# A change to a kernel

A Trainium2 kernel in raw Bass. Each change is traced through the code before it is run; then its result is given, and at the end why.

## The inputs

From the reference program:

~~~python
D_MODEL = 1024
BATCH = 1
SEQ = 256
DEPTH = 2
CHUNK = 64
N_A_LAYERS = max(1, DEPTH // 2)
N_B_LAYERS = DEPTH - N_A_LAYERS
N_HEADS = 16
HEAD_DIM = D_MODEL // N_HEADS
Q_BLOCK = 128
CONV_K = 31
N_EXPERTS = 16
N_GROUPS = 4
EXPERTS_PER_GROUP = N_EXPERTS // N_GROUPS
TOP_K = 2
D_EXPERT = D_MODEL
MOE_BLOCK = 256
ALPHA = (2.0 * DEPTH) ** 0.25
BETA = (8.0 * DEPTH) ** -0.25
LN_EPS = 1e-5
kernel_name = "yoco_conformer_fox_grouped_moe_deepnorm"
_drawn_inputs = setup_inputs
def setup_inputs(seed: int = 0) -> dict:
    key = jax.random.key(seed)
    ks = jax.random.split(key, 32)
    D, H, F, E = D_MODEL, N_HEADS, D_EXPERT, N_EXPERTS
    f32 = jnp.float32
    def nrm(i, shape, scale):
        return jax.random.normal(ks[i], shape, f32) * scale
    w_kvf = jnp.concatenate([
        nrm(20, (D, D), D ** -0.5),
        nrm(21, (D, D), BETA * D ** -0.5),
        nrm(22, (D, H), 0.1 * D ** -0.5)], axis=1)
    return {
        "x": nrm(0, (BATCH, SEQ, D), 1.0),
        "c": nrm(1, (BATCH, D), 1.0),
        "w_ada": nrm(2, (DEPTH, D, 6 * D), 0.1 * D ** -0.5),
        "b_ada": nrm(3, (DEPTH, 6 * D), 0.01),
        "ln_mix_g": 1.0 + nrm(4, (DEPTH, D), 0.02),
        "ln_mix_b": nrm(5, (DEPTH, D), 0.02),
        "ln_ffn_g": 1.0 + nrm(6, (DEPTH, D), 0.02),
        "ln_ffn_b": nrm(7, (DEPTH, D), 0.02),
        "w_pw1": nrm(8, (N_A_LAYERS, D, 2 * D), D ** -0.5),
        "b_pw1": nrm(9, (N_A_LAYERS, 2 * D), 0.01),
        "w_dw": nrm(10, (N_A_LAYERS, CONV_K, 1, D), CONV_K ** -0.5),
        "b_dw": nrm(11, (N_A_LAYERS, D), 0.01),
        "conv_ln_g": 1.0 + nrm(12, (N_A_LAYERS, D), 0.02),
        "conv_ln_b": nrm(13, (N_A_LAYERS, D), 0.02),
        "w_pw2": nrm(14, (N_A_LAYERS, D, D), BETA * D ** -0.5),
        "b_pw2": nrm(15, (N_A_LAYERS, D), 0.01),
        "w_ada_kv": nrm(16, (D, 2 * D), 0.1 * D ** -0.5),
        "b_ada_kv": nrm(17, (2 * D,), 0.01),
        "w_kvf": w_kvf,
        "b_f": 1.0 + 4.0 * jax.random.uniform(ks[23], (H,), f32),
        "w_q": nrm(24, (N_B_LAYERS, D, D), D ** -0.5),
        "w_o": nrm(25, (N_B_LAYERS, D, D), BETA * D ** -0.5),
        "router_w": nrm(26, (D, E), D ** -0.5),
        "router_b": nrm(27, (E,), 0.01),
        "w_gate": nrm(28, (DEPTH, E, D, F), D ** -0.5),
        "w_up": nrm(29, (DEPTH, E, D, F), D ** -0.5),
        "w_down": nrm(30, (DEPTH, E, F, D), BETA * F ** -0.5),
    }
def setup_inputs(seed=0):
    import zlib
    import numpy as np
    out = dict(_drawn_inputs(seed))
    spreads = {}
    factors = {'b_pw1': 3.617, 'conv_ln_g': 3.615, 'b_ada_kv': 4.046}
    for name, (base, spread) in spreads.items():
        noise = np.random.default_rng([zlib.crc32(name.encode()), seed]).standard_normal(out[name].shape)
        drawn = base * np.exp(spread * noise) if base else spread * noise
        out[name] = __import__('jax').numpy.asarray(drawn.astype(out[name].dtype))
    for name, factor in factors.items():
        out[name] = (out[name] * factor).astype(out[name].dtype)
    return out
~~~

## The kernel

This version passes the check below. Parts that the changes do not touch are left out, as marked.

~~~python
import collections
import math
from contextlib import ExitStack
import concourse.bass as bass
from concourse import mybir
F32 = mybir.dt.float32
I32 = mybir.dt.int32
ALU = mybir.AluOpType
ACT = mybir.ActivationFunctionType
AX = mybir.AxisListType
P = 128
BANK = 512
SLOTS = 32
# ... lines 14 to 17 left out
def trunk_kernel(nc, x, c, w_ada, b_ada, ln_mix_g, ln_mix_b, ln_ffn_g, ln_ffn_b,
# ... lines 19 to 21 left out
    DEPTH, E, D, F = w_gate.shape
    SEQ = x.shape[1]
    TAPS = w_dw.shape[1]
    HEADS = b_f.shape[0]
    HD = D // HEADS
    GROUPS, PER = 4, 4
    TT = SEQ // P
    KD = D // P
# ... lines 30 to 33 left out
    assert (D, F, TT, HD, E, DEPTH) == (1024, 1024, 2, 64, GROUPS * PER, 2)
    QUART = D // STRIPS
# ... lines 36 to 59 left out
    home, earlier, visit, opens = [], [], [], {}
    waiting, last_in, visits = collections.deque(range(RING)), {}, collections.Counter()
    for i in range(LOADS):
        l = next((l for l, first in enumerate((L_MOE0, L_MOE1)) if first <= i < first + 6 * E), None)
        if l is not None and i == (L_MOE0, L_MOE1)[l] + RING:
            for s in range(RING, RING + EXTRA):
                waiting.appendleft(s)
                opens[i + s - RING] = l
# ... lines 68 to 72 left out
        earlier.append(None if i in opens else last_in.get(s))
# ... lines 74 to 76 left out
    def frees(index):
        experts = sum(min(max(index + 1 - first, 0), 6 * E) for first in (L_MOE0, L_MOE1))
        of_expert = any(first <= index < first + 6 * E for first in (L_MOE0, L_MOE1))
        return of_expert, experts if of_expert else index + 1 - experts
# ... lines 81 to 98 left out
    with ctx:
        def sb(name, shape, dt=F32):
            return ctx.enter_context(nc.sbuf_tensor(name, shape, dt))
        def sem(name):
            return ctx.enter_context(nc.semaphore(name))
        def slot(index):
            return ring[:, home[index], :] if home[index] < RING else spare
# ... lines 106 to 108 left out
        work = sb("work", [P, 7168 + KD * SEQ])
        hT = work[:, 7168:7168 + KD * SEQ].rearrange("p (k t) -> p k t", k=KD)
# ... lines 111 to 116 left out
        rw = sb("rw", [P, KD, E])
# ... lines 118 to 120 left out
        ident = sb("ident", [P, P])
        before = sb("before", [P, P])
        upto = sb("upto", [P, P])
        ones = sb("ones", [P, P])
        ones_d = sb("ones_d", [P, P])
        lane = sb("lane", [P, 32])
        cmask2 = sb("cmask2", [P, 2, P])
        slots = sb("slots", [P, SLOTS])
# ... lines 129 to 146 stand in the diff
        r_s = sb("r_s", [P, TT])
        r_n = sb("r_n", [P, E])
        r_start = sb("r_start", [P, E])
        place = [sb(f"place{i}", [P, TT]) for i in range(2)]
        late = [sb(f"late{i}", [P, TT]) for i in range(2)]
        share = [sb(f"share{i}", [P, TT]) for i in range(2)]
        blocks_i = sb("blocks_i", [1, E], I32)
        at = [0]
        def part(n, **kw):
            a = work[:, at[0]:at[0] + n]
            at[0] += n
            return a.rearrange(kw["to"], **{k: v for k, v in kw.items() if k != "to"}) if kw else a
        Xg = part(QUART)
        XT = part(QUART, to="p (c s) -> p c s", c=NC)
        hh = part(QUART)
        MOST = SEQ // SLOTS
        hhT_all = part(MOST * QUART)
        hhT = part(QUART, to="p (c s) -> p c s", c=NC)
        yb = part(QUART)
        G = part(TT * SLOTS, to="p (t s) -> p t s", t=TT)
        GW = [part(TT * P, to="p (t r s) -> p t r s", t=TT, r=STRIPS) for _ in range(2)]
        GWT = part(SEQ)
        r_over = part(E * SEQ // SLOTS, to="p (e m) -> p e m", e=E)
# ... lines 170 to 175 stand in the diff
        U = part(KD * (SEQ + PAD + 1), to="p (k t) -> p k t", k=KD)
        CV = part(KD * SEQ, to="p (k t) -> p k t", k=KD)
        colrows = part(D)
        brow = part(D)
        SG = part(2 * SEQ, to="p (b t) -> p b t", b=2)
        crstd = part(SEQ)
        taps4 = CV[:, KD - 1, :].rearrange("p (g k m) -> p g k m", g=4, k=KD)
        at[0] = 0
        KT = part(KD * SEQ, to="p (k t) -> p k t", k=KD)
        QT = part(KD * SEQ, to="p (k t) -> p k t", k=KD)
        V = part(TT * D, to="p (t d) -> p t d", t=TT)
        fz = part(SEQ)
        fe = part(SEQ)
        fl = part(SEQ)
        nfc = part(SEQ)
# ... lines 191 to 193 left out
        at[0] = 3 * KD * SEQ
        ltok = part(TT * HEADS, to="p (t h) -> p t h", t=TT)
        rmax, nmax, rsum, rinv = (part(2 * HEADS, to="p (i s) -> p i s", i=PAIRS) for _ in range(4))
        PRT = [hflat[:, 4 * 3 * P:5 * 3 * P], part(3 * P)]
# ... lines 198 to 200 left out
        PS = ctx.enter_context(nc.psum_tensor("PS", [P, 8, BANK], F32))
        B_GATE, B_UP, B_Y, B_M = 4, 5, 6, 7
# ... lines 203 to 210 left out
        consts = sem("consts")
# ... lines 212 to 244 left out
        cen_ready = sem("cen_ready")
        sq_ready = sem("sq_ready")
        var_done = sem("var_done")
        csd_ready = sem("csd_ready")
        cnorm_ready = sem("cnorm_ready")
        z_ready = sem("z_ready")
        y_ready = sem("y_ready")
# ... lines 252 to 257 stand in the diff
        sel_ready = sem("sel_ready")
        pos_done = sem("pos_done")
        routed = sem("routed")
        G_built = sem("G_built")
        GW_built = sem("GW_built")
        X_summed = sem("X_summed")
        X_copied = sem("X_copied")
        X_turned = sem("X_turned")
# ... lines 266 to 316 left out
                     ("conv", (1, 2), (20, 0), 6), ("u", 4), ("conv", (1, 2), (26, 6), 5),
                     ("conv", (2, 3), (11, 0), 4), ("u", 5), ("conv", (2, 3), (15, 4), 9), ("u", 6),
                     ("conv", (2, 3), (24, 13), 7), ("conv", (3, 4), (20, 0), 2), ("u", 7),
                     ("conv", (3, 4), (22, 2), 9), ("conv", (4,), (11,), 20))
        SHIFTS = 7
        def shifted(n):
            tile = hT[:, :, :].rearrange("p k t -> p (k t)")
            return tile[:, (n % SHIFTS) * SHIFTED:(n % SHIFTS + 1) * SHIFTED]
# ... lines 325 to 331 stand in the diff
        ROWS = 16 * 4
        SPREADS0 = 10
        COUNTED, WEIGHED = 4, 7
        block = ctx.enter_context(nc.Block())
        @block.sync
# ... lines 337 to 343 stand in the diff
                where = slot(index)
                if len(source.shape) == 3:
                    where = where.rearrange("p (k f) -> p k f", k=source.shape[1])
                else:
                    where = where.rearrange("p (q c f) -> p q c f", q=source.shape[1], c=NC)
                sp.dma_start(where, source).then_inc(landed[home[index]], 16)
            def load_wide(index, w):
                for j in range(ADA_G):
                    load(index + j, w[j])
            def load_pair(index, w):
                for h in range(2):
                    load(index + h, w[h])
            def load_experts(index, l):
                for e in range(E):
                    for m, w in enumerate((gate_h, up_h, down_h)):
                        for h in range(2):
                            load(index + 6 * e + 2 * m + h, w[l * E + e, h])
            sp.dma_start(cact[:, :], c.rearrange("o (p k) -> (o p) k", p=P)).then_inc(c_in, 16)
# ... lines 362 to 377 left out
        def _(pool):
# ... lines 379 to 381 left out
            pool.memset(ident[:, :], 0.0).then_inc(consts, 1)
            pool.memset(before[:, :], 1.0).then_inc(consts, 1)
            pool.memset(upto[:, :], 1.0).then_inc(consts, 1)
            pool.memset(cmask2[:, :, :], 0.0).then_inc(consts, 1)
            pool.memset(ones[:, :], 1.0).then_inc(consts, 1)
            pool.memset(ones_d[:, :], 1.0 / D).then_inc(consts, 1)
            pool.memset(plus1[:, :], 1.0).then_inc(consts, 1)
            pool.memset(eps[:, :], LN_EPS).then_inc(consts, 1)
            slots_i = hflat[:, 0:SLOTS].bitcast(I32)
            pool.iota(slots_i, [[1, SLOTS]], base=1, channel_multiplier=0).then_inc(consts, 1)
# ... lines 392 to 400 stand in the diff
            pool.affine_select(out=before[:, :], in_=before[:, :], compare_op=ALU.is_gt, fill=0.0, base=0,
                               pattern=[[1, P]], channel_multiplier=-1).then_inc(consts, 1)
            pool.affine_select(out=upto[:, :], in_=upto[:, :], compare_op=ALU.is_ge, fill=0.0, base=0,
                               pattern=[[1, P]], channel_multiplier=-1).then_inc(consts, 1)
            pool.affine_select(out=cmask2[:, 1, :], in_=cmask2[:, 1, :], compare_op=ALU.is_ge, fill=MASKED, base=0,
                               pattern=[[-1, P]], channel_multiplier=1).then_inc(consts, 1)
            pool.tensor_copy(slots[:, :], slots_i).then_inc(consts, 1)
# ... lines 408 to 413 stand in the diff
            pool.memset(plus1[0:64, 0:1], 0.0).then_inc(consts, 1)
            pool.wait_ge(consts, CONSTS - 5)
            pool.memset(plus1[64:P, 1:2], 0.0).then_inc(consts, 1)
            pool.wait_ge(consts, CONSTS - 4)
            for s in range(4):
                pool.tensor_copy(lane[32 * s:32 * s + 32, :], ident[32 * s:32 * s + 32, 32 * s:32 * s + 32]).then_inc(consts, 1)
            pool.wait_ge(consts, CONSTS)
            for h in range(2):
                pool.dma_start(rw[:, KH * h:KH * (h + 1), :],
                              router_w[HALF * h:HALF * (h + 1), :].rearrange("(p k) e -> p k e", p=P)).then_inc(router_in, 16)
            pool.dma_start(rbias[:, :], router_b.rearrange("(o e) -> o e", o=1).to_broadcast([P, E])).then_inc(router_in, 16)
# ... lines 425 to 430 left out
            for i, f in enumerate(CONV_PE):
                if i >= 2:
                    pool.wait_ge(shift_used, 4 * (i - 1))
                for q in range(4):
                    last = pool.tensor_tensor(stacks(i)[:, q], lane[:, :].unsqueeze(1).to_broadcast([P, FOURS, 32]),
                                              taps4[:, q, f, :].unsqueeze(2).to_broadcast([P, FOURS, 32]), ALU.mult)
# ... lines 437 to 454 left out
        def _(act):
# ... lines 456 to 463 left out
            for r, w in ((0, w_dw[0, :, 0, :]), (ROW_BA, b_pw1.rearrange("o (r d) -> (o r) d", r=2)), (ROW_BDW, b_dw),
                         (ROW_LNG, conv_ln_g), (ROW_LNB, conv_ln_b)):
                act.dma_start(colrows[r:r + w.shape[0], :], w).then_inc(colrows_in, 16)
# ... lines 467 to 474 left out
            def copy_hT():
                for b in (0, 2):
                    act.wait_ge(h_turned, 4 * turned[0] + b + 1)
                    act.activation(hT[:, 2 * b:2 * b + 2, :], PS[:, b, :].rearrange("p (k t) -> p k t", k=2),
                                   ACT.Copy).then_inc(hT_copied, 1)
                turned[0] += 1
            norms = [0]
            def layer_norm_root():
# ... lines 483 to 487 left out
                for t in range(TT):
# ... lines 489 to 491 left out
                        else:
                            y, dst = PS[:, 2 * t:2 * t + 2, :].rearrange("p b n -> p (b n)"), hs[:, t, :]
                    else:
                        y, dst = PS[:, 2 * t:2 * t + 2, :].rearrange("p b n -> p (b n)"), hs[:, t, :]
                    act.activation(dst, y, ACT.Copy).then_inc(y_read, 1)
                for t in range(TT):
                    act.wait_ge(ln_var, norms[0] + 1)
                    act.activation(rstd[:, t:t + 1], mv[:, t, 1:2], ACT.Sqrt, bias=eps[:, 0:1]).then_inc(ln_sd, 1)
                    norms[0] += 1
            def moe(l):
                act.wait_ge(lmax_ready, l + 1)
                act.activation(r_ex[:, :, :], r_ex[:, :, :], ACT.Exp).then_inc(lexp_ready, 1)
                def take_x(n):
                    act.wait_ge(X_summed, n + l)
                    act.activation(Xg, X_ps, ACT.Copy).then_inc(X_copied, 1)
                def hidden_of(n, j):
                    act.wait_ge(gate_done, n)
                    act.activation(hh, gate_ps, ACT.Silu).then_inc(sil_ready, 1)
                    take_x(n + 1)
                    act.wait_ge(hh_turned, n)
                    act.activation(hhT_all[:, bass.ds(j * QUART, QUART)], hhT_ps, ACT.Copy).then_inc(hhT_kept, 1)
                def result_of(n, j):
                    act.wait_ge(hhT_kept, n + 1)
                    act.activation(hhT.rearrange("p c s -> p (c s)"), hhT_all[:, bass.ds(j * QUART, QUART)],
                                   ACT.Copy).then_inc(hhT_copied, 1)
                    act.wait_ge(down_done, n)
                    act.activation(yb, y_ps, ACT.Copy).then_inc(yb_copied, 1)
# ... lines 519 to 539 left out
            def take_shifted(n):
# ... lines 541 to 543 left out
                act.activation(shifted(n), PS[:, 1 + n % 3, 0:SHIFTED], ACT.Copy).then_inc(shift_copied, 1)
# ... lines 545 to 560 left out
            for k in range(KD):
                act.wait_ge(cnorm_ready, k + 1)
                act.activation(hT[:, k, :], CV[:, k, :], ACT.Silu, bias=colv[:, k, ROW_LNB:ROW_LNB + 1],
# ... lines 564 to 569 left out
            for b in range(4):
                act.wait_ge(k_done, 1)
                act.activation(KT[:, 2 * b:2 * b + 2, :], PS[:, b, :].rearrange("p (k t) -> p k t", k=2),
                               ACT.Copy).then_inc(k_copied, 1)
# ... lines 574 to 578 left out
            for b in range(4):
                act.wait_ge(q_done, 1)
                act.activation(QT[:, 2 * b:2 * b + 2, :], PS[:, 4 + b, :].rearrange("p (k t) -> p k t", k=2),
                               ACT.Copy, scale=float(HD) ** -0.5).then_inc(q_copied, 1)
# ... lines 583 to 593 left out
            def take_pT(i):
# ... lines 595 to 597 left out
                act.activation(PRT[1], PS[:, 3, 0:3 * P], ACT.Copy).then_inc(pT_copied, 1)
            def take_o(i):
                act.wait_ge(o_done, i + 1)
                act.activation(hT[:, i, :], PS[:, i % 2, 0:SEQ], ACT.Copy).then_inc(o_copied, 1)
# ... lines 602 to 617 left out
        def _(pe):
            def quarter(index, k, n):
                return slot(index).rearrange("p (k f) -> p k f", k=n)[:, k, :]
            def arrived(index):
                pe.wait_ge(landed[home[index]], 16 * visit[index])
# ... lines 623 to 627 left out
            def ada_load(index, j, bank):
                arrived(index + j)
                for kk in range(2):
                    k = 2 * j + kk
                    for q in range(4):
                        last = pe.matmul(PS[32 * q:32 * q + 32, bank, :], crep[:, k, :],
                                         quarter(index + j, kk, 2)[:, q * BANK:(q + 1) * BANK],
                                         start=(k == 0), stop=(k == KD - 1), tile_position=(0, 32 * q))
                        if kk == q == 0:
# ... lines 637 to 642 left out
            def ada(index, bank):
                for j in range(ADA_G):
                    ada_load(index, j, bank)
# ... lines 646 to 665 left out
            def turn_h():
                n = hs_turned[0]
                pe.wait_ge(h_ready, 2 * n + 2)
                for b in range(4):
                    for k in (2 * b, 2 * b + 1):
                        for t in range(TT):
                            last = pe.transpose(PS[:, b, (k % 2) * SEQ + t * P:(k % 2) * SEQ + (t + 1) * P],
                                                hs[:, t, k * P:(k + 1) * P], ident[:, :])
# ... lines 674 to 676 left out
            def project(index, banks, done=None, chunk_ready=None):
                for h in range(2):
                    arrived(index + h)
                    for kk in range(KH):
                        k = KH * h + kk
                        if chunk_ready is not None:
                            pe.wait_ge(chunk_ready, k + 1)
                        for t in range(TT):
                            for q in range(2):
                                last = pe.matmul(PS[:, banks + 2 * t + q, :], hT[:, k, t * P:(t + 1) * P],
                                                 quarter(index + h, kk, KH)[:, q * BANK:(q + 1) * BANK],
# ... lines 688 to 695 left out
            def project_T(index, banks, done):
                for h in range(2):
                    arrived(index + h)
                    for kk in range(KH):
                        k = KH * h + kk
                        for f in range(KD):
                            last = pe.matmul(PS[:, banks + f // 2, (f % 2) * SEQ:(f % 2 + 1) * SEQ],
                                             quarter(index + h, kk, KH)[:, f * P:(f + 1) * P], hT[:, k, :],
                                             start=(k == 0 and f % 2 == 0), stop=(k == KD - 1),
                                             skip_group_check=True)
# ... lines 706 to 710 left out
                owed[0] = 1
            def norm_spreads(l, which, ada_index=None):
                spread_mod(modv[l], (2, 5)[which])
                if ada_index is not None:
                    pe.wait_ge(y_read, TT * (2 * l + which + 1))
                    ada(ada_index, 0)
                pe.wait_ge(rows_in[l], ROWS)
# ... lines 718 to 727 stand in the diff
                        behind(pe.matmul(PS[:, b, :], ident[0:1, 1:2].to_broadcast([1, P]), hs[0:1, 0, 0:BANK],
                                         start=True, stop=False, skip_group_check=True))
                if l > 0:
                    zero_sums()
                if l == 0:
                    for j in range(ADA_G // 2):
                        ada_load(L_ADA1_G0, j, B_Y)
                pe.wait_ge(sel_ready, l + 1)
                pe.matmul(PS[:, B_UP, 0:E], before[:, :], r_sel[:, 0, :], start=True, stop=True)
                pe.matmul(PS[:, B_UP, E:2 * E], ones[:, :], r_sel[:, 0, :], start=True, stop=False)
                pe.matmul(PS[:, B_UP, E:2 * E], before[:, :], r_sel[:, 1, :], start=False, stop=True)
                pe.matmul(PS[:, B_M, 0:E], ones[:, :], r_sel[:, 0, :], start=True, stop=False)
                pe.matmul(PS[:, B_M, 0:E], ones[:, :], r_sel[:, 1, :], start=False, stop=True).then_inc(pos_done, 1)
# ... lines 741 to 746 left out
                def sum_x(n):
                    pe.wait_ge(G_built, n + l)
                    for t in range(TT):
                        for q in range(STRIPS):
                            last = pe.matmul(X_ps[SLOTS * q:SLOTS * (q + 1), :], G[:, t, :],
                                             hs[:, t, q * QUART:(q + 1) * QUART], start=(t == 0),
                                             stop=(t == TT - 1), tile_position=(0, SLOTS * q),
                                             skip_group_check=True)
                    last.then_inc(X_summed, 1)
                def turn_x(n):
                    pe.wait_ge(X_copied, n + l)
                    for cc in range(NC):
                        last = pe.transpose(XT_ps[:, cc * P:(cc + 1) * P], Xg[:, cc * P:(cc + 1) * P], ident[:, :])
                    last.then_inc(X_turned, 1)
                def strips(load, h, rows, dst, signal):
                    arrived(load + h)
                    for kk in range(KH):
                        q, cc = divmod(KH * h + kk, NC)
                        for s in range(STRIPS):
                            last = pe.matmul(dst[SLOTS * s:SLOTS * (s + 1), :], rows[:, cc, SLOTS * q:SLOTS * (q + 1)],
                                             quarter(load + h, kk, KH)[:, QUART * s:QUART * (s + 1)],
                                             start=(h == 0 and kk == 0), stop=(h == 1 and kk == KH - 1),
                                             tile_position=(0, SLOTS * s), skip_group_check=True)
                    last.then_inc(signal, 1)
                def turn_hh(n):
                    pe.wait_ge(hh_ready, n)
                    columns = hh.rearrange("s (p c) -> s c p", c=NC)
                    for cc in range(NC):
                        last = pe.transpose(hhT_ps[:, cc * P:(cc + 1) * P], columns[:, cc, :], ident[:, :])
                    last.then_inc(hh_turned, 1)
                def turn_gw(n):
                    pe.wait_ge(GW_built, n)
                    for t in range(TT):
                        last = pe.transpose(GWT_ps[:, t * P:(t + 1) * P],
                                            GW[0][:, t, :, :].rearrange("p r s -> p (r s)"), ident[:, :])
                    last.then_inc(GW_turned, 1)
                def combine(n, closes=False):
                    pe.wait_ge(yb_copied, n)
                    pe.wait_ge(GWT_copied, n)
                    for t in range(TT):
                        for s in range(STRIPS):
                            last = pe.matmul(sums(t, s),
                                      GWT[SLOTS * s:SLOTS * (s + 1), t * P:(t + 1) * P],
                                      yb[SLOTS * s:SLOTS * (s + 1), :], start=False,
                                      stop=(closes and t == TT - 1), tile_position=(SLOTS * s, 0),
                                      skip_group_check=True)
# ... lines 793 to 815 left out
                for e in range(E):
                    blocks = pe.value_load(blocks_i[0:1, e:e + 1], min_val=1, max_val=MOST)
                    with pe.Fori(0, blocks):
                        hidden_of(pe.snap(n_pe) + 1, index + 6 * e)
                        pe.reg_add(n_pe, n_pe, 1)
                    with pe.Fori(0, blocks):
                        result_of(pe.snap(m_pe) + 1, index + 6 * e)
# ... lines 823 to 828 left out
            pe.wait_ge(consts, CONSTS)
# ... lines 830 to 833 left out
            for k in range(KD):
                last = pe.transpose(PS[:, B_Y, k * 40:k * 40 + NROWS], colrows[0:NROWS, k * P:(k + 1) * P],
                                    ident[0:NROWS, 0:NROWS])
            last.then_inc(cols_turned, 1)
            pe.wait_ge(cols_copied, 1)
            for q in range(4):
                for s in range(4):
                    of_shift = colv[:, :, s:TAPS:4]
                    last = pe.matmul(PS[32 * s:32 * s + 32, 1, 64 * q:64 * (q + 1)].rearrange("p (k m) -> p k m", k=KD)[:, :, 0:of_shift.shape[2]],
                                     ident[:, 32 * q:32 * q + 32], of_shift, start=True, stop=True,
                                     tile_position=(0, 32 * s), skip_group_check=True)
# ... lines 845 to 852 left out
            for f in range(KD):
                for g in range(2):
                    for j in range(4):
                        if f == g == 0:
                            arrived(L_PW1 + j)
                        for kk in range(2):
                            k = 2 * j + kk
                            last = pe.matmul(PS[:, f, g * SEQ:(g + 1) * SEQ],
                                             quarter(L_PW1 + j, kk, 2)[:, g * D + f * P:g * D + (f + 1) * P],
                                             hT[:, k, :], start=(k == 0), stop=(k == KD - 1), skip_group_check=True)
                            if f == KD - 1 and g == 1 and kk == 1 and j < 3:
# ... lines 864 to 868 left out
            def shift_u(i):
                f = CONV_PE[i]
                pe.wait_ge(u_ready, f + 1)
                for q in range(4):
# ... lines 873 to 875 left out
                    for s in range(4):
                        last = pe.matmul(PS[32 * s:32 * s + 32, 1 + n % 3, 0:SHIFTED], ident[:, 32 * q:32 * q + 32],
                                         U[:, f, s:s + SHIFTED], start=True, stop=True, tile_position=(0, 32 * s),
                                         skip_group_check=True)
                    last.then_inc(u_shifted, 1)
            def conv_fours(i):
# ... lines 882 to 884 left out
                for m in range(FOURS):
                    for q in range(4):
                        last = pe.matmul(PS[32 * q:32 * q + 32, f, 0:SEQ], stacks(i)[:, q, m, :],
                                         shifted(4 * i + q)[:, 4 * m:4 * m + SEQ], start=(m == 0), stop=(m == FOURS - 1),
                                         tile_position=(0, 32 * q), skip_group_check=True)
# ... lines 890 to 936 left out
            for k in range(KD):
                last = pe.matmul(PS[0:HEADS, 0, 0:SEQ], wf[:, k, :], hT[:, k, :], start=(k == 0), stop=(k == KD - 1))
# ... lines 939 to 946 left out
            for t in range(TT):
                last = pe.transpose(PS[:, 0, t * HEADS:(t + 1) * HEADS], fl[0:HEADS, t * P:(t + 1) * P],
                                    ident[0:HEADS, 0:HEADS])
# ... lines 950 to 953 left out
            for r in (0, HD):
                pe.matmul(PS[r:r + HEADS, 2, 0:P], ltok[:, 0, :], upto[:, :], start=True, stop=True,
                          tile_position=(0, r), skip_group_check=True)
                pe.matmul(PS[r:r + HEADS, 2, P:2 * P], ltok[:, 0, :], ones[:, :], start=True, stop=False,
                          tile_position=(0, r), skip_group_check=True)
                last = pe.matmul(PS[r:r + HEADS, 2, P:2 * P], ltok[:, 1, :], upto[:, :], start=False, stop=True,
                                 tile_position=(0, r), skip_group_check=True)
# ... lines 961 to 963 left out
            def scores(i):
                if i >= 2:
                    pe.wait_ge(exp_done, i - 1)
                for t in range(TT):
                    o, n = (0, P)[t], (t + 1) * P
                    for r in range(2):
                        h = slice(HD * r, HD * r + HD)
                        pe.matmul(PS[:, 4 + 2 * (i % 2) + r, o:o + n], QT[h, i, t * P:(t + 1) * P], KT[h, i, 0:n],
                                  start=True, stop=False, tile_position=(HD * r, 0), skip_group_check=True)
                    for r in range(2):
                        h = slice(HD * r, HD * r + HD)
                        one = HD * r + 2 * i + r
                        last = pe.matmul(PS[:, 4 + 2 * (i % 2) + r, o:o + n], ident[h, one:one + 1].to_broadcast([HD, P]),
                                         nfc[h, 0:n], start=False, stop=True, tile_position=(HD * r, 0),
                                         skip_group_check=True)
                last.then_inc(s_done, 1)
            def turn_probs(i):
# ... lines 981 to 983 left out
                for r in range(2):
                    for n in range(3):
                        last = pe.matmul(PS[:, 2 + r, n * P:(n + 1) * P], PR[:, i % 2, r, n * P:(n + 1) * P],
                                         diagonal(i, 2 * r + (0, 1, 1)[n]), start=True, stop=True, skip_group_check=True)
                last.then_inc(p_turned, 1)
            def weigh(i):
# ... lines 990 to 992 left out
                for n in range(3):
                    t, k = (0, 1, 1)[n], (0, 0, 1)[n]
                    for r in range(2):
                        h = 2 * i + r
                        last = pe.matmul(PS[HD * r:HD * r + HD, i % 2, t * P:(t + 1) * P], V[:, k, h * HD:(h + 1) * HD],
                                         PRT[r][:, n * P:(n + 1) * P], start=(n != 2), stop=(n != 1),
                                         tile_position=(0, HD * r), skip_group_check=True)
# ... lines 1000 to 1017 left out
        def _(dve):
            chain = [0]
            def link(ins):
                chain[0] += 1
                ins.then_inc(dchain, 1)
                dve.wait_ge(dchain, chain[0])
            turned, adas, spreads, norms, ys = [0], [0], [0], [0], [0]
            def copy_hT():
                for b in (1, 3):
                    dve.wait_ge(h_turned, 4 * turned[0] + b + 1)
                    dve.tensor_copy(hT[:, 2 * b:2 * b + 2, :],
                                    PS[:, b, :].rearrange("p (k t) -> p k t", k=2)).then_inc(hT_copied, 1)
                turned[0] += 1
            def add_ada(tile, g, bank):
                adas[0] += 1
                dve.wait_ge(ada_done, adas[0])
                dve.scalar_tensor_tensor(out=tile[:, g, :], in0=tile[:, g, :], scalar=plus1[:, g:g + 1],
                                         in1=PS[:, bank, :], op0=ALU.add, op1=ALU.add).then_inc(ada_added, 1)
# ... lines 1036 to 1051 left out
            def modulate():
# ... lines 1053 to 1057 left out
                for t in range(TT):
                    last = dve.tensor_tensor(chunks(t), by_chunk(xs[:, t, :]), by_chunk(row), ALU.mult)
# ... lines 1060 to 1062 left out
                for t in range(TT):
                    dve.tensor_tensor(chunks(t), chunks(t), by_chunk(row), ALU.add).then_inc(h_ready, 1)
# ... lines 1065 to 1068 left out
            def close_sublayer(ada_next=None, done=None):
                ys[0] += 1
                row = spread_banks()
                for t in range(TT):
                    dve.wait_ge(y_read, 2 * (ys[0] - 1) + t + 1)
                    last = dve.tensor_tensor(hs[:, t, :], hs[:, t, :], row, ALU.mult)
                last.then_inc(spread_used, 1)
                dve.wait_ge(spread_used, spreads[0])
                for t in range(TT):
                    last = dve.scalar_tensor_tensor(out=xs[:, t, :], in0=xs[:, t, :], scalar=ALPHA, in1=hs[:, t, :],
                                                    op0=ALU.mult, op1=ALU.add)
                link(last)
# ... lines 1081 to 1083 left out
                link(last)
                for t in range(TT):
                    dve.bn_aggr(mv[:, t, :], stats[:, t, :, :].rearrange("p q s -> p (q s)")).then_inc(ln_var, 1)
                norms[0] += 2
                dve.wait_ge(ln_sd, norms[0])
                link(dve.reciprocal(rstd[:, :], rstd[:, :]))
                for t in range(TT):
                    last = dve.tensor_scalar(xs[:, t, :], xs[:, t, :], mv[:, t, 0:1], rstd[:, t:t + 1],
                                             ALU.subtract, ALU.mult)
                link(last)
                if ada_next is not None:
# ... lines 1095 to 1107 stand in the diff
                dve.tensor_tensor(r_ex[:, :, :], r_p[:, :, :], r_s[:, :].unsqueeze(2).to_broadcast([P, TT, E]),
                                  ALU.subtract).then_inc(lmax_ready, 1)
                dve.wait_ge(lexp_ready, l + 1)
                link(dve.tensor_reduce(r_s[:, :], r_ex[:, :, :], AX.X, ALU.add))
                link(dve.reciprocal(r_s[:, :], r_s[:, :]))
                link(dve.tensor_tensor(r_p[:, :, :], r_ex[:, :, :], r_s[:, :].unsqueeze(2).to_broadcast([P, TT, E]), ALU.mult))
# ... lines 1114 to 1126 stand in the diff
                link(dve.tensor_tensor(wg, wg, gb, ALU.mult))
                link(dve.tensor_reduce(r_s[:, :], r_w[:, :, :], AX.X, ALU.add))
                link(dve.reciprocal(r_s[:, :], r_s[:, :]))
                link(dve.tensor_tensor(r_wn[:, :, 0:E], r_w[:, :, :], r_s[:, :].unsqueeze(2).to_broadcast([P, TT, E]), ALU.mult))
                dve.memset(GWT, 0.0).then_inc(none_pending, 1)
                if l == 0:
                    dve.memset(yb, 0.0).then_inc(none_pending, 1)
                dve.wait_ge(none_pending, 2 + l)
# ... lines 1135 to 1140 left out
                link(dve.tensor_tensor(r_over[:, :, :], PS[:, B_M, 0:E].unsqueeze(2).to_broadcast([P, E, SEQ // SLOTS]),
                                       limits[:, :].unsqueeze(1).to_broadcast([P, E, SEQ // SLOTS]), ALU.is_gt))
                link(dve.tensor_reduce(r_n[:, :], r_over[:, :, :], AX.X, ALU.add))
                dve.tensor_copy(blocks_i[:, :], r_n[0:1, :]).then_inc(counted, 1)
                link(dve.tensor_tensor(r_before[:, :, :], ahead[:, :, :],
                                       r_n[:, :].unsqueeze(1).to_broadcast([P, E, E]), ALU.mult))
                link(dve.tensor_reduce(r_start[:, :], r_before[:, :, :], AX.X, ALU.add))
                link(dve.scalar_tensor_tensor(out=r_pos[:, :, :],
                                              in0=PS[:, B_UP, 0:TT * E].rearrange("p (t e) -> p t e", t=TT), scalar=1.0,
                                              in1=r_start[:, :].unsqueeze(1).to_broadcast([P, TT, E]),
                                              op0=ALU.add, op1=ALU.add))
                link(dve.tensor_tensor(r_pos[:, :, :], r_pos[:, :, :], r_sel[:, :, :], ALU.mult))
                dve.tensor_reduce(place[0][:, :], r_pos[:, :, :], AX.X, ALU.max).then_inc(counted, 1)
                dve.tensor_reduce(place[1][:, :], r_pos[:, :, :], AX.X, ALU.add).then_inc(counted, 1)
                dve.wait_ge(counted, COUNTED * l + 3)
                dve.tensor_tensor(place[1][:, :], place[1][:, :], place[0][:, :], ALU.subtract).then_inc(counted, 1)
                dve.wait_ge(counted, COUNTED * (l + 1))
                dve.sem_inc(routed, 1)
                def build_G(n):
# ... lines 1160 to 1163 left out
                    for t in range(TT):
                        last = dve.scalar_tensor_tensor(out=G[:, t, :], in0=slots[:, :], scalar=place[1][:, t:t + 1],
                                                        in1=G[:, t, :], op0=ALU.is_equal, op1=ALU.add)
                    last.then_inc(G_built, 1)
                def build_GW(n):
                    every = slots[:, :].unsqueeze(1).to_broadcast([P, STRIPS, SLOTS])
                    for i in range(2):
                        for t in range(TT):
                            last = dve.tensor_scalar(GW[i][:, t, :, :], every, late[i][:, t:t + 1], share[i][:, t:t + 1],
                                                     ALU.is_equal, ALU.mult)
                    last.then_inc(GW_begun, 1)
                    dve.wait_ge(GW_begun, n)
                    dve.tensor_tensor(GW[0], GW[0], GW[1], ALU.add).then_inc(GW_built, 1)
# ... lines 1177 to 1179 left out
                def hidden_of(n):
                    for i in range(2):
                        last = dve.tensor_scalar(place[i][:, :], place[i][:, :], float(SLOTS), None, ALU.subtract)
# ... lines 1183 to 1187 left out
                    dve.tensor_tensor(hh, hh, up_ps, ALU.mult).then_inc(hh_ready, 1)
                    take_xT(n + 1)
                def result_of(n):
                    build_GW(n)
                    for i in range(2):
                        last = dve.tensor_scalar(late[i][:, :], late[i][:, :], float(SLOTS), None, ALU.subtract)
# ... lines 1194 to 1201 left out
                dve.tensor_tensor(r_hit[:, :, :], r_pos[:, :, :],
                                  place[0][:, :].unsqueeze(2).to_broadcast([P, TT, E]), ALU.is_equal).then_inc(weighed, 1)
                dve.wait_ge(weighed, WEIGHED * l + 1)
                dve.tensor_tensor(r_hit[:, :, :], r_hit[:, :, :], r_wn[:, :, :], ALU.mult).then_inc(weighed, 1)
                dve.wait_ge(weighed, WEIGHED * l + 2)
                dve.tensor_reduce(share[0][:, :], r_hit[:, :, :], AX.X, ALU.add).then_inc(weighed, 1)
                dve.tensor_tensor(r_wn[:, :, :], r_wn[:, :, :], r_hit[:, :, :], ALU.subtract).then_inc(weighed, 1)
                dve.wait_ge(weighed, WEIGHED * l + 4)
                dve.tensor_reduce(share[1][:, :], r_wn[:, :, :], AX.X, ALU.add).then_inc(weighed, 1)
# ... lines 1211 to 1227 left out
            link(dve.memset(U[:, :, PAD + SEQ:PAD + SEQ + 1], 0.0))
            dve.wait_ge(consts, CONSTS)
            dve.wait_ge(c_acted, 1)
            dve.tensor_copy(crep[:, :, :], cact[:, :].unsqueeze(2).to_broadcast([P, KD, 32])).then_inc(c_spread, 1)
# ... lines 1232 to 1245 left out
            for step, f, *taps in DVE_STEPS:
                if step == "u":
                    dve.wait_ge(sig_ready, f + 1)
                    dve.scalar_tensor_tensor(out=U[:, f, PAD:PAD + SEQ], in0=PS[:, f, 0:SEQ],
                                             scalar=colv[:, f, ROW_BA:ROW_BA + 1], in1=SG[:, f % 2, :],
                                             op0=ALU.add, op1=ALU.mult).then_inc(u_ready, 1)
# ... lines 1252 to 1254 left out
                for i in range(count):
                    for fc, j0 in zip(f, first):
                        j = j0 + i
                        if j == 0:
                            dve.wait_ge(u_ready, fc + 1)
                            ins = dve.tensor_scalar(CV[:, fc, :], U[:, fc, 0:SEQ], colv[:, fc, 0:1],
                                                    colv[:, fc, ROW_BDW:ROW_BDW + 1], ALU.mult, ALU.add)
                        else:
                            dve.wait_ge(dchain, tap_done[fc])
                            ins = dve.scalar_tensor_tensor(out=CV[:, fc, :], in0=U[:, fc, j:j + SEQ],
                                                           scalar=colv[:, fc, j:j + 1], in1=CV[:, fc, :],
                                                           op0=ALU.mult, op1=ALU.add)
# ... lines 1267 to 1277 left out
            for k in range(KD):
                dve.tensor_tensor(CV[:, k, :], CV[:, k, :], PS[:, 4, 0:SEQ], ALU.subtract).then_inc(cen_ready, 1)
            dve.wait_ge(cen_ready, KD)
            dve.wait_ge(csd_ready, 1)
            link(dve.reciprocal(crstd, crstd))
            for k in range(KD):
                dve.tensor_tensor(CV[:, k, :], CV[:, k, :], crstd, ALU.mult).then_inc(cnorm_ready, 1)
# ... lines 1285 to 1298 left out
            link(dve.tensor_scalar(fz[0:HEADS, :], PS[0:HEADS, 0, 0:SEQ], bf[:, 0:1], None, ALU.add))
            link(dve.tensor_scalar(fe[0:HEADS, :], fz[0:HEADS, :], -1.0, None, ALU.mult))
            dve.tensor_tensor(fe[0:HEADS, :], fe[0:HEADS, :], fz[0:HEADS, :], ALU.max).then_inc(fz_ready, 1)
            dve.wait_ge(fln_ready, 1)
            dve.scalar_tensor_tensor(out=fl[0:HEADS, :], in0=fz[0:HEADS, :], scalar=0.0, in1=fe[0:HEADS, :],
                                     op0=ALU.min, op1=ALU.subtract).then_inc(logf_ready, 1)
# ... lines 1305 to 1310 left out
            for r in (0, HD):
                last = dve.tensor_scalar(nfc[r:r + HEADS, :], PS[r:r + HEADS, 2, 0:SEQ], -1.0, None, ALU.mult)
            last.then_inc(fcum_copied, 1)
            def row_max(i):
                dve.wait_ge(s_done, i + 1)
                for r in range(2):
                    for t in range(TT):
                        where = PS[:, 4 + 2 * (i % 2) + r, (0, P)[t]:(P, 3 * P)[t]]
                        mask = cmask2[:, 1 - t:2, :].rearrange("p b n -> p (b n)")
                        last = dve.tensor_tensor_reduce(out=where, in0=where, in1=mask, scale=1.0, scalar=MASKED,
                                                        op0=ALU.add, op1=ALU.max, accum_out=rmax[:, i, 2 * r + t:2 * r + t + 1])
                link(last)
                dve.tensor_scalar(nmax[:, i, :], rmax[:, i, :], -1.0, None, ALU.mult).then_inc(nmax_ready, 1)
# ... lines 1324 to 1349 left out
def kernel(**inputs):
# ... lines 1351 to 1360 left out
    shape = arrays["in_x_dram"].shape
# ... lines 1362 to 1365 left out
~~~

## The check

Each version is built for the chip and then run in the instruction-level simulator with its race detector on. The run must end, and the outputs must be finite and agree with the reference within bounds. A version can fail by a data race, a semaphore race, a deadlock, NaN or inf, wrong values, a read of memory that it has not written, or a refusal by the build. The simulator fills memory that was never written with NaN and refuses most reads of bytes that still belong to an earlier tile.

## Change 1, to the kernel above

~~~diff
--- before.py
+++ after.py
@@ -129,18 +129,16 @@
         limits = sb("limits", [P, SEQ // SLOTS])
         ahead = sb("ahead", [P, E, E])
         plus1 = sb("plus1", [P, 3])
-        later = sb("later", [P, 2 * GROUPS, PER])
+        lower = sb("lower", [P, PER, PER])
         eps = sb("eps", [P, 1])
         stats = sb("stats", [P, TT, 2, 6])
         mv = sb("mv", [P, TT, 2])
         rstd = sb("rstd", [P, TT])
         r_ex = sb("r_ex", [P, TT, E])
         r_p = sb("r_p", [P, TT, E])
-        r_c = sb("r_c", [P, 2 * GROUPS, PER])
         r_rk = sb("r_rk", [P, 2 * GROUPS, PER])
         r_sel = sb("r_sel", [P, TT, E])
         r_gs = sb("r_gs", [P, TT, GROUPS])
-        r_gc = sb("r_gc", [P, TT, GROUPS])
         r_gr = sb("r_gr", [P, TT, GROUPS])
         r_w = sb("r_w", [P, TT, E])
         r_wn = sb("r_wn", [P, TT, E])
@@ -170,6 +168,8 @@
         r_before = part(E * E, to="p (e f) -> p e f", e=E)
         r_hit = part(TT * E, to="p (t e) -> p t e", t=TT)
         r_pos = part(TT * E, to="p (t e) -> p t e", t=TT)
+        r_ge = part(2 * GROUPS * PER * PER, to="p (r i j) -> p r i j", i=PER, j=PER)
+        r_gt = part(2 * GROUPS * PER * PER, to="p (r i j) -> p r i j", i=PER, j=PER)
         assert at[0] <= 7168 + KD * SEQ - EXTRA * KH * D
         spare = work[:, 7168 + KD * SEQ - KH * D:7168 + KD * SEQ]
         at[0] = 0
@@ -252,6 +252,8 @@
         y_read = sem("y_read")
         ln_var = sem("ln_var")
         ln_sd = sem("ln_sd")
+        logits_parted = sem("logits_parted")
+        parts_copied = sem("parts_copied")
         logits_done = sem("logits_done")
         lmax_ready = sem("lmax_ready")
         lexp_ready = sem("lexp_ready")
@@ -325,7 +327,7 @@
         def stacks(i):
             tile = hs[:, :, :].rearrange("p t d -> p (t d)")
             return tile[:, (i % 2) * D:(i % 2 + 1) * D].rearrange("p (g m c) -> p g m c", g=4, c=32)
-        CONSTS = 26
+        CONSTS = 27
         COLROWS = 16 * 5
         LATER = 16 * 9
         ROUTER = 16 * 6
@@ -337,7 +339,7 @@
         def _(sp):
             def load(index, source):
                 if index in opens:
-                    sp.wait_ge(logits_done, opens[index] + 1)
+                    sp.wait_ge(logits_parted, opens[index] + 1)
                 elif earlier[index] is not None:
                     of_expert, count = frees(earlier[index])
                     sp.wait_ge(expert_free if of_expert else half_free, count)
@@ -392,9 +394,7 @@
             limits_i = hflat[:, SLOTS:SLOTS + SEQ // SLOTS].bitcast(I32)
             pool.iota(limits_i, [[SLOTS, SEQ // SLOTS]], base=0, channel_multiplier=0).then_inc(consts, 1)
             pool.memset(ahead[:, :, :], float(SLOTS)).then_inc(consts, 1)
-            for v in range(PER):
-                last = pool.memset(later[:, :, v:v + 1], float(PER - 1 - v))
-            last.then_inc(consts, 1)
+            pool.memset(lower[:, :, :], 1.0).then_inc(consts, 1)
             pool.wait_ge(consts, 12)
             pool.affine_select(out=ident[:, :], in_=ident[:, :], compare_op=ALU.not_equal, fill=1.0, base=0,
                                pattern=[[1, P]], channel_multiplier=-1).then_inc(consts, 1)
@@ -408,6 +408,8 @@
             pool.tensor_copy(limits[:, :], limits_i).then_inc(consts, 1)
             pool.affine_select(out=ahead[:, :, :], in_=ahead[:, :, :], compare_op=ALU.is_gt, fill=0.0, base=0,
                                pattern=[[1, E], [-1, E]], channel_multiplier=0).then_inc(consts, 1)
+            pool.affine_select(out=lower[:, :, :], in_=lower[:, :, :], compare_op=ALU.is_gt, fill=0.0, base=0,
+                               pattern=[[1, PER], [-1, PER]], channel_multiplier=0).then_inc(consts, 1)
             pool.wait_ge(consts, CONSTS - 7)
             pool.memset(limits[:, 0:1], -1.0).then_inc(consts, 1)
             pool.wait_ge(consts, CONSTS - 6)
@@ -718,10 +720,18 @@
                 spread_ln(2 * which)
                 spread_ln(2 * which + 1)
             def moe(index, l):
+                for kk in range(2):
+                    for q in range(4):
+                        last = pe.matmul(PS[32 * q:32 * q + E, B_GATE, 0:SEQ], rw[:, 2 * q + kk, :], hT[:, 2 * q + kk, :],
+                                         start=(kk == 0), stop=(kk == 1), tile_position=(0, 32 * q),
+                                         skip_group_check=True)
+                last.then_inc(logits_parted, 1)
+                pe.wait_ge(parts_copied, l + 1)
                 for t in range(TT):
-                    for k in range(KD):
-                        last = pe.matmul(PS[:, B_GATE, t * E:(t + 1) * E], hT[:, k, t * P:(t + 1) * P],
-                                         rw[:, k, :], start=(k == 0), stop=(k == KD - 1))
+                    for q in range(4):
+                        r = slice(32 * q, 32 * q + E)
+                        last = pe.matmul(PS[:, B_UP, 2 * E + t * E:2 * E + (t + 1) * E], Xg[r, t * P:(t + 1) * P], ident[r, r],
+                                         start=(q == 0), stop=(q == 3), tile_position=(32 * q, 0), skip_group_check=True)
                 last.then_inc(logits_done, 1)
                 def zero_sums():
                     for b in range(4):
@@ -1095,13 +1105,22 @@
                     add_ada(*ada_next, 0)
                 with_row(xs, xs, ALU.mult)
                 with_row(xs, xs, ALU.add, done)
-            def ranks(rank, compared, values, n):
-                for d in range(1, n):
-                    link(dve.tensor_tensor(compared[:, :, 0:n - d], values[:, :, 0:n - d], values[:, :, d:n], ALU.is_ge))
-                    link(dve.tensor_tensor(rank[:, :, d:n], rank[:, :, d:n], compared[:, :, 0:n - d], ALU.add))
-                    link(dve.tensor_tensor(rank[:, :, 0:n - d], rank[:, :, 0:n - d], compared[:, :, 0:n - d], ALU.subtract))
+            def ranks(rank, values, rows):
+                n = values.shape[-1]
+                mine = values.unsqueeze(3).to_broadcast([P, rows, n, n])
+                others = values.unsqueeze(2).to_broadcast([P, rows, n, n])
+                dve.tensor_tensor(r_gt[:, 0:rows], others, mine, ALU.is_gt)
+                link(dve.tensor_tensor(r_ge[:, 0:rows], others, mine, ALU.is_ge))
+                link(dve.tensor_tensor(r_ge[:, 0:rows], r_ge[:, 0:rows],
+                                       lower[:, :, :].unsqueeze(1).to_broadcast([P, rows, n, n]), ALU.mult))
+                link(dve.tensor_tensor(r_ge[:, 0:rows], r_ge[:, 0:rows], r_gt[:, 0:rows], ALU.max))
+                link(dve.tensor_reduce(rank, r_ge[:, 0:rows], AX.X, ALU.add))
             def moe(l):
-                lg = PS[:, B_GATE, 0:TT * E].rearrange("p (t e) -> p t e", t=TT)
+                lg = PS[:, B_UP, 2 * E:2 * E + TT * E].rearrange("p (t e) -> p t e", t=TT)
+                dve.wait_ge(logits_parted, l + 1)
+                for q in range(4):
+                    last = dve.tensor_copy(Xg[32 * q:32 * q + E, :], PS[32 * q:32 * q + E, B_GATE, 0:SEQ])
+                last.then_inc(parts_copied, 1)
                 dve.wait_ge(logits_done, l + 1)
                 link(dve.tensor_tensor(r_p[:, :, :], lg, rbias[:, :].unsqueeze(1).to_broadcast([P, TT, E]), ALU.add))
                 link(dve.tensor_reduce(r_s[:, :], r_p[:, :, :], AX.X, ALU.max))
@@ -1114,13 +1133,11 @@
                 pg = r_p[:, :, :].rearrange("p t (g i) -> p (t g) i", g=GROUPS)
                 selg = r_sel[:, :, :].rearrange("p t (g i) -> p (t g) i", g=GROUPS)
                 wg = r_w[:, :, :].rearrange("p t (g i) -> p (t g) i", g=GROUPS)
-                link(dve.tensor_copy(r_rk[:, :, :], later[:, :, :]))
-                ranks(r_rk, r_c, pg, PER)
+                ranks(r_rk[:, :, :], pg, 2 * GROUPS)
                 link(dve.tensor_scalar(selg, r_rk[:, :, :], 2.0, None, ALU.is_lt))
                 link(dve.tensor_tensor(wg, pg, selg, ALU.mult))
                 link(dve.tensor_reduce(r_gs[:, :, :].rearrange("p t g -> p (t g)"), wg, AX.X, ALU.add))
-                link(dve.tensor_copy(r_gr[:, :, :], later[:, 0:TT, :]))
-                ranks(r_gr, r_gc, r_gs, GROUPS)
+                ranks(r_gr[:, :, :], r_gs[:, :, :], TT)
                 link(dve.tensor_scalar(r_gs[:, :, :], r_gr[:, :, :], 1.0, None, ALU.is_lt))
                 gb = r_gs[:, :, :].rearrange("p t g -> p (t g)").unsqueeze(2).to_broadcast([P, 2 * GROUPS, PER])
                 dve.tensor_tensor(selg, selg, gb, ALU.mult).then_inc(sel_ready, 1)
~~~

### Trace

1. Hunks in order.
- a. `later` becomes `lower` [P,4,4]; `r_c` and `r_gc` are removed.
- b. `r_ge` and `r_gt` are added, 128 words each, as parts of `work` after `r_pos`.
- c. New semaphores `logits_parted` and `parts_copied`.
- d. `CONSTS` goes from 26 to 27.
- e. SP's loads in `opens` wait on `logits_parted` instead of `logits_done`.
- f. Pool: one memset of `lower` replaces four memsets of `later`.
- g. Pool: a new `affine_select` on `lower`, incrementing `consts`.
- h. PE: partial logits go to bank 4 (`B_GATE`) in four column tiles; four row-tile matmuls per t then sum them from `Xg` into bank 5 (`B_UP`), columns 32 to 63.
- i. DVE: `ranks` is rewritten, four copies move bank 4 into `Xg`, and `lg` is read from bank 5.
- j. DVE: new calls to `ranks`, with the seeding copies removed.

2. Constants (d, f, g). Before `pool.wait_ge(consts, 12)`, eight memsets, two iotas, `ahead` and `lower` give 12 increments. Seven follow (ident, before, upto, cmask2, slots, limits, ahead), giving 19, and `lower` makes 20. `CONSTS - 7` is 20. The tail adds limits, plus1 twice and lane four times, which is six. One more line, left out, stands between `CONSTS - 6` and the first `plus1` memset, and the waits `- 6` and `- 5` need one increment there. The total is 27. `lower` is set before the wait for 12 and is final at 20. DVE reads it after `dve.wait_ge(consts, CONSTS)`.

3. Space in `work` (b). `QUART` is 256 if `STRIPS` is 4, which 128/32 slots suggests; its definition is left out. The sum is Xg, XT, hh 768; hhT_all 2048; hhT, yb 512; G 64; GW 512; GWT 256; r_over 128; r_before 256; r_hit, r_pos 64. That is 4608, and 4864 with the new parts. With `KH` = 4 and one spare slot the limit is 9216 − 4096 = 5120 words: 19456 bytes against 20480. `EXTRA` must be 1 or less, since the passing 4608 would not fit under 1024. The assertion holds, and `r_ge`/`r_gt` end before `spare` at word 5120.

4. The moved SP wait (e). `spare` covers words 5120 to 9215, which includes `hT` at 7168. Could the load overwrite `hT` while PE still reads it? After the change the printed readers of `hT` in `moe` are the eight partial matmuls. `last.then_inc(logits_parted, 1)` sits on the last of them. The Trainium skill, "TensorE: Matmul & The Clock Gate", states that matmuls start and end in program order, so one increment on the last tile covers all eight. The second stage reads only `Xg`, below word 5120, and `ident`, a tensor of its own. Layer 0 waits for 1 and layer 1 for 2, matching one increment per `moe`.

5. First stage on PE (h). For q = 0, kk = 0 it uses chunk 0, output partitions 0–15, start. For q = 3, kk = 0 it uses chunk 6, partitions 96–111, start. For kk = 1 it uses chunks 1, 3, 5, 7, accumulating. All eight chunks are covered once. Each start clears bank 4 only in its own quadrant, so the four groups are independent. The operands are `rw[:, k, :]` [128,16] and `hT[:, k, :]` [128,256], paired by k as in the removed loop. The output is 256 fp32 columns, within one bank. These are column tiles on disjoint partitions, which may share a bank.

6. The copy into `Xg` (i). DVE waits `logits_parted >= l + 1`, then copies partitions 0–15, 32–47, 64–79 and 96–111, 256 columns each, which equals `QUART`. PE waits `parts_copied >= l + 1` and reads exactly those rows (`r = slice(32*q, 32*q + E)`), so no unwritten row of `Xg` is read. ACT's `take_x` writes `Xg` only after `X_summed`. That follows the second stage in PE order, since `sum_x` comes later and its increment is on a matmul. No cycle forms: PE signals, DVE copies, PE resumes. The ordering against the previous layer's users of words 0–255 lies partly in lines left out.

7. Second stage on PE (h). For t = 0 the four matmuls write `PS[:, B_UP, 32:48]`:
- q = 0: `tile_position=(0,0)`, `Xg` rows 0–15, start.
- q = 1: `(32,0)`, rows 32–47, accumulate.
- q = 2: `(64,0)`, accumulate.
- q = 3: `(96,0)`, stop.

For t = 1 the same four write columns 48–63. The arithmetic is right: each matmul gives the transpose of one partial through `ident[r, r]`, a 16×16 identity, and the sum is the logits. The start at t = 1 clears bits but leaves columns 32–47 intact.

Do these four writes conflict? They come from four different row tiles, each writes all 128 partitions of bank 5, and no wait stands between them. The Trainium skill, "PSUM — Partial Sum Buffer", states that different row tiles cannot access one bank at the same time and that software must synchronise them. It records the collision error for 4 or more fp32 columns per matmul; here there are 16. Program order does not separate them, because matmuls in different row groups run concurrently, starting a few nanoseconds apart. `skip_group_check=True` adds no ordering.

8. Is the row-tile pattern already present in safe form? In `scores`, row tile r writes bank `4 + 2*(i%2) + r`, one bank per row tile. For `combine`, `zero_sums` clears four banks for four strips beforehand, though `sums` itself is left out. The new loop is the printed case where four row tiles target one bank and the same columns back to back. The conflict arises between q = 0 and q = 1 at t = 0 in layer 0, on every schedule.

9. Bank 5 against DVE. DVE reads `lg` after `logits_done`. PE's next writes to bank 5 (columns 0–31) wait on `sel_ready`, which DVE raises after the linked read of `lg`. That pair is ordered.

10. `ranks` (i, j). `mine[i,j]` is v[i], `others[i,j]` is v[j], and `lower[i,j]` is 1 where i − j > 0. The rank counts j with v[j] > v[i], or v[j] ≥ v[i] with j < i. The old code counted earlier entries on ≥ and later ones on >, which is the same rule. Shapes are [P,8,4,4] and [P,2,4,4], with the partition plus three free dimensions. `r_gt` is written without its own link, but the linked `is_ge` and the linked multiply stand between it and the `max` that reads it. The second call rewrites `r_gt` after linked readers. The removed seeding copies carried only their own links, and `tensor_reduce` now writes the ranks whole.

11. Weighing. Counts, space, the SP wait, the `Xg` hand-over and the ranks all close. The unlinked `r_gt` write is a minor possible complaint, and it comes later in the run. The fault met first is the unsynchronised accumulation of four row tiles into bank 5. It should be reported as a PSUM bank conflict in the first `moe`. A refusal of the same pattern at build time is the less likely form.

Verdict before the run: it fails with a data race (chance of passing: 22 in 100).

### Result

The version failed with a data race.

~~~text
PsumBankConflict: PSUM bank conflict (core 0): PE WRITE(PS) and the earlier PE WRITE(PS) both use PSUM bank 5, partitions 0-31, and nothing orders them: the earlier instruction is PE instruction #531 and engine PE is only synchronized with PE instructions through #530. PSUM collision: two Tensor Engine matmuls from different row tiles (stationary operands at SBUF partitions 0 and 32, tiling mode 32x128) write the same PSUM bank quadrant (partitions 0-127 and 0-127) without ordering. The PE array runs different row tiles of one tiling mode concurrently; on trn2 this is NRT error 1004 (PSUM_COLLISION) at 4 or more fp32 columns per matmul and silently wrong sums at 1-2 columns.
Prior Instruction I-4281 :  PE Matmult wait:S[parts_copied]>=1 out=[dt.float32@PS_set+2592:[[4096, 128], [1, 16]]] in=[dt.float32@ident_set:[[128, 16], [1, 16]], dt.float32@work_set:[[9216, 16], [1, 128]]] start_tensor_calc=True stop_tensor_calc=False tile_size=(32, 128) tile_position=(0, 0) 
Current Instruction I-4282 :  PE Matmult out=[dt.float32@PS_set+2592:[[4096, 128], [1, 16]]] in=[dt.float32@ident_set+4128:[[128, 16], [1, 16]], dt.float32@work_set+294912:[[9216, 16], [1, 128]]] start_tensor_calc=False stop_tensor_calc=False tile_size=(32, 128) tile_position=(32, 0) 
~~~

## Trying a fix

Step 7 found this fault. PE #531, I-4281, with stationary `Xg` rows from partition 0, and I-4282, with rows from 32, both write bank 5 at `PS_set+2592`; nothing orders them. A repair must sum the partials without switching row tiles: one contraction over 128 partitions against `lane`.

~~~diff
--- before.py
+++ after.py
@@ -729,8 +729,6 @@
                 pe.wait_ge(parts_copied, l + 1)
                 for t in range(TT):
-                    for q in range(4):
-                        r = slice(32 * q, 32 * q + E)
-                        last = pe.matmul(PS[:, B_UP, 2 * E + t * E:2 * E + (t + 1) * E], Xg[r, t * P:(t + 1) * P], ident[r, r],
-                                         start=(q == 0), stop=(q == 3), tile_position=(32 * q, 0), skip_group_check=True)
+                    last = pe.matmul(PS[:, B_UP, 2 * E + t * E:2 * E + (t + 1) * E], Xg[:, t * P:(t + 1) * P], lane[:, 0:E],
+                                     start=True, stop=True, skip_group_check=True)
                 last.then_inc(logits_done, 1)
                 def zero_sums():
@@ -1119,4 +1117,5 @@
                 lg = PS[:, B_UP, 2 * E:2 * E + TT * E].rearrange("p (t e) -> p t e", t=TT)
                 dve.wait_ge(logits_parted, l + 1)
+                link(dve.memset(Xg, 0.0))
                 for q in range(4):
                     last = dve.tensor_copy(Xg[32 * q:32 * q + E, :], PS[32 * q:32 * q + E, B_GATE, 0:SEQ])
~~~

Each t now has one full-height matmul, so no two row tiles meet in bank 5. `lane[:, 0:E]` holds a one at row 32q + e, column e, and zeros in the other rows, so the four partials are summed. The rows that the copies skip are now read; the linked `memset` makes them zero before the copies. No count or space changes. The remaining risk is a hidden fault later, such as the ordering of `work` in layer 1. Chance of passing: 84 in 100.

The patched version passed the check.

The run confirms the cause and the cure: no row tile but one remains in the second stage. It was not run on a chip. The cause's "A repair must sum the partials without switching row tiles" is too strong, since a wait between the row tiles would also do, and so would separate banks whose partial sums are added afterwards. The forecast's "No count or space changes" misses one more `dchain` increment per `moe`, which `link` counts. Given up are the four row tiles. No run tested the `memset` alone.

## Why change 1 failed

Step 7 has the rule that decides the case, from the Trainium skill, "PSUM — Partial Sum Buffer": software must order writes from different row tiles into one bank. By that page a chip is in the same danger. The removed loop was protected because `hT[:, k, t * P:(t + 1) * P]` and `rw[:, k, :]` span all 128 partitions, so its accumulating matmuls never changed row tile.

The trace in hindsight. Step 7 decided it, and step 8 named the reported pair. Step 2 is false in its tail, though its total of 27 stands: no line is left out between the wait for `CONSTS - 6` and the first `plus1` memset. That memset is itself the increment between `CONSTS - 6` and `CONSTS - 5`, and limits, `plus1` twice and `lane` four times make seven, not six. Step 3 guessed `STRIPS` (and so `QUART`), `KH` and `EXTRA`; the run began, so the assertion held. Steps 6 and 8 leaned on left-out lines for the earlier users of `Xg` and for `sums`. The result excludes a refusal at build time. The patched version leaves `ranks` untouched, so the unlinked `r_gt` write, which step 11 called a possible complaint, drew no report from the checker.

To carry over. When matmuls whose `tile_position` rows differ write PSUM, whether into the same columns or not, check whether they write the same bank and quadrant with nothing ordering them. Program order on PE does not separate row tiles of one tiling mode that write one bank and quadrant, so use separate banks or quadrants, a wait or an explicit drain, or one row tile, such as one matmul over all the rows.
